# Two attention layers and a gated recurrent layer over 256 tokens

A Trainium2 kernel in raw Bass, and a series of changes to it. Each change is traced through the code, then its result is given.

The kernel runs two attention and feed-forward layers and a third layer with pooling, convolution and a linear recurrence over 256 tokens of width 1024. The sync queue streams weight slabs through the three places of `raw`; ScalarE and VectorE split each slab into `w_hi` and `w_lo`, and TensorE forms three products per tile into the banks of `ps`. The modulation vectors come from `ada_w`, whose parts are numbered m: VectorE multiplies each half of a part by a column of `c_act` and adds it into `ada_sum`, counting the halves in `ada_acc`. The first eight parts are loaded by the sync queue into `ada_raw` and into `raw` before the slabs need it, and later parts by the GpSimd queue. The queues are ordered against each other by explicit semaphores, such as `first_mods`, `slab_loaded`, `slab_hi`, `slab_lo` and `slab_done`.

## The inputs

The reference program's inputs, by name, type and shape:

~~~text
x: float32 [1, 256, 1024]
c: float32 [1, 1024]
rel_bias: float32 [32, 8]
ada_w: float32 [2, 1024, 6144]
ada_b: float32 [2, 6144]
norm_g: float32 [2, 4, 1024]
moba_w_qkv: float32 [1, 1024, 3072]
moba_w_o: float32 [1, 1024, 1024]
diff_w_qkv: float32 [1, 1024, 3072]
diff_w_o: float32 [1, 1024, 1024]
diff_lambda: float32 [1, 4, 64]
diff_subln_g: float32 [1, 128]
ffn_w_in: float32 [2, 1024, 5632]
ffn_w_out: float32 [2, 2816, 1024]
p_2: float32 [1, 1, 256, 256]
norm_mix_g_2: float32 [1, 1024]
w_in_2: float32 [1, 1024, 1536]
pool_w_2: float32 [1, 4, 128, 128]
pool_b_2: float32 [1, 4, 128]
pool_scale_2: float32 [1, 512]
conv_w_2: float32 [1, 4, 512]
conv_b_2: float32 [1, 512]
gate_a_w_2: float32 [1, 8, 64, 64]
gate_a_b_2: float32 [1, 8, 64]
gate_x_w_2: float32 [1, 8, 64, 64]
gate_x_b_2: float32 [1, 8, 64]
lru_L_2: float32 [1, 512]
w_out_2: float32 [1, 1024, 1024]
norm_mlp_g_2: float32 [1, 1024]
w_up_2: float32 [1, 1024, 4096]
w_down_2: float32 [1, 4096, 1024]
norm_ple_g_2: float32 [1, 1024]
w_ple_gate_2: float32 [1, 1024, 1024]
b_ple_gate_2: float32 [1, 1024]
w_ple_proj_2: float32 [1, 256, 1024]
norm_final_g_2: float32 [1024]
~~~

## The kernel

This version passes the check below. Parts that the changes do not touch are left out, as marked.

~~~python
import math
from contextlib import ExitStack
import numpy as np
import concourse.bass as bass
from concourse import mybir
F32 = mybir.dt.float32
F32R = mybir.dt.float32r
BF16 = mybir.dt.bfloat16
ACT = mybir.ActivationFunctionType
ALU = mybir.AluOpType
AX_X = mybir.AxisListType.X
P = 128
D = 1024
KT = D // P
S = 256
ST = S // P
DEPTH = 2
HEADS = 8
HD = D // HEADS
HALF = HD // 2
D_FF = -(-8 * D // (3 * 256)) * 256
N_BUCKETS = 32
MAX_EXACT = N_BUCKETS // 2
MAX_DISTANCE = 2048
EPS = 1e-6
NEG_INF = -1e30
LAMBDA_INIT = 0.8 - 0.6 * math.exp(-0.3 * 1)
D_MIX_HALF = D // 2
CT = D_MIX_HALF // P
POOL_WINDOWS = (2, 4, 8, 16)
MAX_WINDOW = max(POOL_WINDOWS)
CONV = 4
LRU_C = 8.0
LRU_BLOCK = 64
D_FF_2 = 4 * D
PLE = 256
RING = 3
SLAB = 2048
PAIRS = HEADS // 2
FF_CHUNKS = D_FF // 256
UP_CHUNKS = D_FF_2 // 256
PER_LAYER = 3 * PAIRS + KT // 2 + 3 * FF_CHUNKS
ATTN = [l * PER_LAYER for l in range(DEPTH)]
OPROJ = [a + 3 * PAIRS for a in ATTN]
FFN = [o + KT // 2 for o in OPROJ]
MIX_IN = DEPTH * PER_LAYER
MIX_OUT = MIX_IN + 6
MLP = MIX_OUT + 4
PLE_PROJ = MLP + 2 * UP_CHUNKS
PLE_GATE = PLE_PROJ + 1
N_SLABS = PLE_GATE + 4
SH_A, SC_A, G_A, SH_F, SC_F, G_F = range(6)
ADA_RING = 3
FLIP_BANKS = [4, 5, 6, 7, 3, 2]
MISC = 3
FF_ACC = [4, 5, 6, 7]
PROJ_BANKS = [1, 2, 4, 5]
OP_ACC = [sorted({0, 1, 2, 4, 7} - {(a + 3 * PAIRS - 1) % RING}) for a in ATTN]
ROW_C = 6 * DEPTH * KT
R_NORM, R_MIX, R_MLP, R_PLE, R_FINAL, R_PLE_B, R_CONV_W, R_CONV_B, R_GA_B = 0, 64, 72, 80, 88, 96, 104, 120, 124
N_VECTORS = 14
N_LATE = 6
LRUC_STEPS = 17
R_GX_B, R_L, R_POOL_B, R_POOL_S, R_SUBLN = 0, 4, 8, 12, 16
class Slab:
    def __init__(self, first, stride=0, i=0):
        self.first, self.stride, self.i = first, stride, i
    def __add__(self, k):
        return Slab(self.first + k, self.stride, self.i)
    @property
    def place(self):
        return self.first % RING
    @property
    def turn(self):
        return self.first // RING + (self.stride // RING) * self.i if self.stride else self.first // RING
    def plus(self, k):
        return self.first + k + self.stride * self.i if self.stride else self.first + k
def bucket(n):
    if n < MAX_EXACT:
        return n
    f = np.float32
    large = MAX_EXACT + int(np.log(f(n) / f(MAX_EXACT)) / f(math.log(MAX_DISTANCE / MAX_EXACT))
                            * f(N_BUCKETS - MAX_EXACT))
    return min(large, N_BUCKETS - 1)
def bucket_runs():
    runs, j = [], 0
    while j < S:
        b, e = bucket(S - 1 - j), j
        while e < S and bucket(S - 1 - e) == b:
            e += 1
        runs.append((j, e, b))
        j = e
    return runs
def build(nc, x, c, rel_bias, ada_w, ada_b, norm_g, moba_w_qkv, moba_w_o, diff_w_qkv, diff_w_o, diff_lambda,
          diff_subln_g, ffn_w_in, ffn_w_out, p_2, norm_mix_g_2, w_in_2, pool_w_2, pool_b_2, pool_scale_2,
          conv_w_2, conv_b_2, gate_a_w_2, gate_a_b_2, gate_x_w_2, gate_x_b_2, lru_L_2, w_out_2, norm_mlp_g_2,
          w_up_2, w_down_2, norm_ple_g_2, w_ple_gate_2, b_ple_gate_2, w_ple_proj_2, norm_final_g_2, out):
    V, A, T, G = nc.vector, nc.scalar, nc.tensor, nc.gpsimd
    ds = bass.ds
    LINE = 3 * P
    line_dram = nc.dram_tensor("bias_line", (HEADS, LINE), F32, kind="Internal").ap()
    with ExitStack() as ctx:
        def sb(name, shape, dt=F32):
            return ctx.enter_context(nc.sbuf_tensor(name, shape, dt))
        def sem(name):
            return ctx.enter_context(nc.semaphore(name))
        raw = sb("raw", [P, RING, SLAB])
        w_hi = sb("w_hi", [P, RING, SLAB], F32R)
        w_lo = sb("w_lo", [P, RING, SLAB], F32R)
        ada_raw = sb("ada_raw", [P, ADA_RING, 2, D])
        ada_sum = sb("ada_sum", [P, 3, D])
        xt = sb("xt", [P, KT, S])
        y = sb("y", [P, KT, S])
# ... lines 114 to 121 left out
        hid_lo = sb("hid_lo", [P, 2, S], F32R)
        qkv = sb("qkv", [P, 3, 2, S])
        bias = sb("bias", [P, HEADS, LINE])
        prob = sb("prob", [P, 4, LINE])
        pt = sb("pt", [P, 2, LINE])
        tabA = sb("tabA", [P, P])
# ... lines 128 to 153 left out
        inv_t = sb("inv_t", [P, MAX_WINDOW])
        lruc = sb("lruc", [P, 8, CT])
        rowsA, rowsB, rowsC = (hid[:].rearrange("p a b -> p (a b)")[:, n * P:(n + 1) * P] for n in range(3))
        def hidden_parts(chunk):
            at = slice(4 + 2 * (chunk - 1), 6 + 2 * (chunk - 1))
            return (hid_hi[:], hid_lo[:]) if chunk == 0 else (o_hi[:, at], o_lo[:, at])
        ada_hi, ada_lo = (o[:].rearrange("p a b -> p (a b)")[:, 0:D] for o in (o_hi, o_lo))
        small_w = qkv[:].rearrange("p a b c -> p (a b c)").rearrange("p (g t d) -> p g t d", g=3, t=CT)
        p_in = pt[:, :, 0:PLE]
        PADC = CONV - 1
        ul = prob[:].rearrange("p a b -> p (a b)")[:, 0:CT * (PADC + S)].rearrange("p (t s) -> p t s", t=CT)
        flat = ada_raw[:].rearrange("p a b c -> p (a b c)")
        view = lambda n: flat[:, n * CT * S:(n + 1) * CT * S].rearrange("p (t s) -> p t s", t=CT)
        xb, gate_r, gate_i, a_t, th, mult = (view(n) for n in range(6))
        bias_flat = bias[:].rearrange("p a b -> p (a b)")
        lru_h = bias_flat[:, 0:CT * S].rearrange("p (t s) -> p t s", t=CT)
        gelu_t = bias_flat[:, CT * S:2 * CT * S].rearrange("p (t s) -> p t s", t=CT)
        pool_d = bias_flat[:, 2 * CT * S:3 * CT * S].rearrange("p (t s) -> p t s", t=CT)
        PADW = MAX_WINDOW
        asum = ada_sum[:].rearrange("p a b -> p (a b)")
        win = [asum[:, n * 1280:n * 1280 + CT * (PADW + S)].rearrange("p (t s) -> p t s", t=CT) for n in range(2)]
        up = y[:].rearrange("p a b -> p (a b)")[:, 0:CT * (PADW + S)].rearrange("p (t s) -> p t s", t=CT)
        proj = bias[:].rearrange("p a b -> p (a b)")[:, 0:KT * S].rearrange("p (t s) -> p t s", t=KT)
        gate = silu_g
        out_tok = ada_raw[:, 0]
        x_tok = y[:].rearrange("p a b -> p (a b)").rearrange("p (t d) -> p t d", t=ST)
        ps = ctx.enter_context(nc.psum_tensor("ps", [P, 8, 512], F32))
        def acc(banks, t):
            return ps[:, banks[t // 2], (t % 2) * S:(t % 2) * S + S]
        slab_loaded = [sem(f"slab_loaded_{i}") for i in range(RING)]
        slab_hi, slab_lo, slab_done = sem("slab_hi"), sem("slab_lo"), sem("slab_done")
        first_mods = [sem(f"first_mods_{i}") for i in range(6)]
        ada_loaded = [sem(f"ada_loaded_{i}") for i in range(ADA_RING)]
        ada_acc, ada_reduced, mod_ready, gain_ready = (
            sem(n) for n in ("ada_acc", "ada_reduced", "mod_ready", "gain_ready"))
        c_pair_ready = sem("c_pair_ready")
        ada_hi_ready, ada_lo_ready = sem("ada_hi_ready"), sem("ada_lo_ready")
        rows_loaded, x_loaded = sem("rows_loaded"), sem("x_loaded")
        rowsA_loaded = sem("rowsA_loaded")
        ident_step, const_ready, diag_zero = sem("ident_step"), sem("const_ready"), sem("diag_zero")
        tab_turned, tab_ready, c_ready = sem("tab_turned"), sem("tab_ready"), sem("c_ready")
        rel_turned, rel_ready, line_zero, line_ready, line_stored, bias_loaded = (
            sem(n) for n in ("rel_turned", "rel_ready", "line_zero", "line_ready", "line_stored", "bias_loaded"))
        x_turned, x_ready, x_pool_ready, y_gained = (
            sem(n) for n in ("x_turned", "x_ready", "x_pool_ready", "y_gained"))
        sq_ready, sq_used, rms_ready, rstd_ready = (
            sem(n) for n in ("sq_ready", "sq_used", "rms_ready", "rstd_ready"))
# ... lines 201 to 215 left out
            sem(n) for n in ("mix_out", "conv_step", "gates_done", "gates_out", "lru_exp",
                             "lru_step", "lru_mult", "lru_scan"))
        pads_zero, pool_step, pool_done, pool_mm, pool_out, gelu_ready, lru_ready = (
            sem(n) for n in ("pads_zero", "pool_step", "pool_done", "pool_mm", "pool_out", "gelu_ready",
                             "lru_ready"))
        mix_hi, mix_ready = sem("mix_hi"), sem("mix_ready")
        p_turned, p_hi_ready, p_lo_ready = (sem(n) for n in ("p_turned", "p_hi_ready", "p_lo_ready"))
        proj_out, gate_scaled, gate_out, gate_mixed = (
            sem(n) for n in ("proj_out", "gate_scaled", "gate_out", "gate_mixed"))
        final_ready, final_turned, rms_turned, stored = (
            sem(n) for n in ("final_ready", "final_turned", "rms_turned", "stored"))
        out_act, out_dve, lru_in, inv_ready, rel_loaded, late_loaded = (
            sem(n) for n in ("out_act", "out_dve", "lru_in", "inv_ready", "rel_loaded", "late_loaded"))
        lam_loaded, bias_turned, bias_ready = sem("lam_loaded"), sem("bias_turned"), sem("bias_ready")
        def first_mod_place(m):
            if 3 <= m < 6:
                return raw[:, m - 3].rearrange("p (k n) -> p k n", k=2), first_mods[m % 6]
            return ada_raw[:, (m + 1) % ADA_RING], first_mods[m % 6]
        def wait_x(engine, update, b):
            if 1 <= update <= 4:
                if b < 2:
                    engine.wait_ge(x_pool_ready, 2 * (update - 1) + b + 1)
                else:
                    engine.wait_ge(x_ready, 2 + 2 * update + b - 1)
            else:
                engine.wait_ge(x_ready, (4 * update if update == 0 else 4 * update - 8) + b + 1)
        def cols(w, start):
            return w.rearrange("(k p) n -> p k n", p=P)[:, :, ds(start, 256)]
        def rows(w, j):
            return w.rearrange("(j k p) n -> p j k n", p=P, k=2)[:, ds(j, 1)].rearrange("p j k n -> p (j k) n")
        w_qkv = [moba_w_qkv[0], diff_w_qkv[0]]
        w_o = [moba_w_o[0], diff_w_o[0]]
        as_cols = lambda t: t.rearrange("p (k n) -> p k n", k=KT)
        as_rows = lambda t: t.rearrange("p (k n) -> p k n", k=2)
        def row_tiles(v):
            return v.rearrange("(t p) -> t p", p=P)
        block = ctx.enter_context(nc.Block())
        @block.sync
        def _(sp):
            def load(n, src, by_rows):
                if n.stride or n.first >= RING:
                    sp.wait_ge(slab_lo, n.plus(1 - RING))
                else:
                    sp.wait_ge(ada_acc, 2 * (n.first + 4))
                place = raw[:, n.place]
                sp.dma_start(as_rows(place) if by_rows else as_cols(place), src)\
                    .then_inc(slab_loaded[n.place], 16)
            sp.dma_start(rowsA[0:ROW_C, :], ada_b.rearrange("l (t p) -> (l t) p", p=P)).then_inc(rowsA_loaded, 16)
            sp.dma_start(rowsA[ROW_C:ROW_C + KT, :], row_tiles(c[0])).then_inc(rowsA_loaded, 16)
            sp.dma_start(rel_rows[:], rel_bias).then_inc(rel_loaded, 16)
            def first_mod(m):
                buffer, done = first_mod_place(m)
                if m >= 6:
                    sp.wait_ge(ada_acc, 2 * (m - 5))
                sp.dma_start(buffer, rows(ada_w[0][:, ds(m // 4 * D, D)], m % 4)).then_inc(done, 16)
            first_mod(0)
            first_mod(1)
            sp.dma_start(x_tok, x[0].rearrange("(t p) d -> p t d", p=P)).then_inc(x_loaded, 16)
            for m in range(2, 6):
                first_mod(m)
            vectors = (
                (rowsB, R_NORM, 4 * DEPTH * KT, norm_g.rearrange("l n (t p) -> (l n t) p", p=P)),
                (rowsB, R_MIX, KT, row_tiles(norm_mix_g_2[0])), (rowsB, R_MLP, KT, row_tiles(norm_mlp_g_2[0])),
                (rowsB, R_PLE, KT, row_tiles(norm_ple_g_2[0])), (rowsB, R_FINAL, KT, row_tiles(norm_final_g_2)),
                (rowsB, R_PLE_B, KT, row_tiles(b_ple_gate_2[0])),
                (rowsB, R_CONV_W, CONV * CT, conv_w_2[0].rearrange("k (t p) -> (k t) p", p=P)),
                (rowsB, R_CONV_B, CT, row_tiles(conv_b_2[0])),
                (rowsB, R_GA_B, CT, gate_a_b_2[0].rearrange("(t h) d -> t (h d)", h=2)),
                (rowsC, R_GX_B, CT, gate_x_b_2[0].rearrange("(t h) d -> t (h d)", h=2)),
                (rowsC, R_L, CT, row_tiles(lru_L_2[0])), (rowsC, R_POOL_B, CT, pool_b_2[0]),
                (rowsC, R_POOL_S, CT, row_tiles(pool_scale_2[0])), (rowsC, R_SUBLN, 1, diff_subln_g),
            )
            assert len(vectors) == N_VECTORS
            for dst, r, n, src in vectors:
                sp.dma_start(dst[r:r + n, :], src).then_inc(rows_loaded, 16)
            first_mod(6)
            first_mod(7)
            for l in range(DEPTH):
                for t in range(3):
                    load(Slab(ATTN[l] + t), cols(w_qkv[l], t * D), False)
                with sp.Fori(1, PAIRS) as j:
                    for t in range(3):
                        load(Slab(ATTN[l] + t, 3, j), cols(w_qkv[l], j * 256 + t * D), False)
                for j in range(KT // 2):
                    load(Slab(OPROJ[l] + j), rows(w_o[l], j), True)
                load(Slab(FFN[l]), cols(ffn_w_in[l], 0), False)
                load(Slab(FFN[l] + 1), cols(ffn_w_in[l], D_FF), False)
                with sp.Fori(0, FF_CHUNKS - 1) as j:
                    n = Slab(FFN[l] + 2, 3, j)
                    load(n, cols(ffn_w_in[l], j * 256 + 256), False)
                    load(n + 1, cols(ffn_w_in[l], j * 256 + (D_FF + 256)), False)
                    load(n + 2, rows(ffn_w_out[l], j), True)
                load(Slab(FFN[l] + 3 * FF_CHUNKS - 1), rows(ffn_w_out[l], FF_CHUNKS - 1), True)
                if l == 0:
                    sp.dma_start(lam_in[:], bass.AP(diff_lambda.tensor, 0, [[0, P], [HALF, 4], [1, HALF]]))\
                        .then_inc(lam_loaded, 16)
            sp.wait_ge(diag_zero, 1)
            late = [(p_in, p_2[0, 0].rearrange("(t p) d -> p t d", p=P)),
                    (small_w[:, 2], pool_w_2[0].rearrange("g c d -> c g d"))]
            for g, w in enumerate((gate_a_w_2, gate_x_w_2)):
                for hh in range(2):
                    at = slice(hh * LRU_BLOCK, (hh + 1) * LRU_BLOCK)
                    late.append((small_w[at, g, :, at], w[0].rearrange("(t h) i j -> h i t j", h=2)[hh]))
            assert len(late) == N_LATE
            for dst, src in late:
                sp.dma_start(dst, src).then_inc(late_loaded, 16)
            for s, col in enumerate((512, 768, 0, 256, 1024, 1280)):
                load(Slab(MIX_IN + s), cols(w_in_2[0], col), False)
            for j in range(KT // 2):
                load(Slab(MIX_OUT + j), rows(w_out_2[0], j), True)
            load(Slab(MLP), cols(w_up_2[0], 0), False)
            with sp.Fori(0, (UP_CHUNKS - 1) // 3) as i:
                for c3 in range(3):
                    n = Slab(MLP + 1 + 2 * c3, 6, i)
                    load(n, cols(w_up_2[0], i * 768 + 256 * (c3 + 1)), False)
                    load(n + 1, rows(w_down_2[0], i * 3 + c3), True)
            load(Slab(MLP + 2 * UP_CHUNKS - 1), rows(w_down_2[0], UP_CHUNKS - 1), True)
            load(Slab(PLE_PROJ), rows(w_ple_proj_2[0], 0), True)
            for j in range(4):
                load(Slab(PLE_GATE + j), cols(w_ple_gate_2[0], 256 * j), False)
            for t in range(ST):
                sp.wait_ge(out_act, t + 1)
                sp.wait_ge(out_dve, t + 1)
                sp.dma_start(out[0, t * P:(t + 1) * P, :], out_tok[:, t]).then_inc(stored, 16)
            sp.wait_ge(stored, 16 * ST)
        @block.gpsimd
        def _(pool):
            def load_ada(l, kp, col, place, need):
                pool.wait_ge(ada_acc, need)
                pool.dma_start(ada_raw[:, place], rows(ada_w[l][:, ds(col, D)], kp)).then_inc(ada_loaded[place], 16)
            G.memset(ident[:], 0.0).then_inc(ident_step, 1)
            pool.wait_ge(ident_step, 1)
            G.affine_select(out=ident[:], in_=ident[:], compare_op=ALU.not_equal, fill=1.0, base=0,
                            pattern=[[-1, P]], channel_multiplier=1).then_inc(ident_step, 1)
            G.memset(flip[:], 0.0).then_inc(ident_step, 1)
            pool.wait_ge(ident_step, 3)
            G.affine_select(out=flip[:], in_=flip[:], compare_op=ALU.not_equal, fill=1.0, base=1 - P,
                            pattern=[[1, P]], channel_multiplier=1).then_inc(ident_step, 1)
            G.memset(line[:], NEG_INF).then_inc(line_zero, 1)
            pool.wait_ge(line_zero, 1)
            pool.wait_ge(rel_ready, 1)
            for a, b, k in bucket_runs():
                last = G.tensor_copy(line[:, a:b], rel_t[:, k:k + 1].to_broadcast([HEADS, b - a]))
            last.then_inc(line_ready, 1)
            pool.wait_ge(line_ready, 1)
            pool.dma_start(line_dram, line[:]).then_inc(line_stored, 16)
            pool.wait_ge(line_stored, 16)
            for first, at, width in ((0, 0, S), (P, S, P)):
                src = bass.AP(line_dram.tensor, first, [[1, P], [LINE, HEADS], [1, width]])
                pool.dma_start(bias[:, :, at:at + width], src).then_inc(bias_loaded, 16)
            for t in range(MAX_WINDOW):
                last = G.memset(inv_t[:, t:t + 1], 1.0 / (t + 1))
            last.then_inc(inv_ready, 1)
            with pool.Fori(0, PAIRS) as j:
                for c3 in range(3):
                    load_ada(0, j, (G_A + c3) * D, c3, j * 6 + 2 * (8 + c3 - 2))
            def add_y_pairs(i):
                for b in range(2):
                    pair = slice(2 * b, 2 * b + 2)
                    pool.wait_ge(y_scaled, 4 * i + b + 1)
                    G.tensor_tensor(xt[:, pair], xt[:, pair], y[:, pair], ALU.add).then_inc(x_pool_ready, 1)
            for m in range(20, 24):
                load_ada(0, m % 4, G_F * D, (m + 1) % 3, 2 * (m - 2))
            add_y_pairs(0)
            with pool.Fori(0, 5) as i:
                for kp in range(4):
                    load_ada(1, kp, i * D, (kp + 1) % 2, i * 8 + 2 * (24 + kp - 1))
            add_y_pairs(1)
            with pool.Fori(0, PAIRS) as j:
                load_ada(1, j, G_F * D, 2, j * 2 + 2 * 44)
            pool.wait_ge(o_ready, DEPTH * PAIRS)
            G.memset(qkv[:], 0.0).then_inc(diag_zero, 1)
            add_y_pairs(2)
            add_y_pairs(3)
        @block.tensor
        def _(pe):
            def three(out_ap, hi_s, lo_s, hi_m, lo_m, start, stop):
                T.matmul(out_ap, hi_s, hi_m, start=start, stop=False, skip_group_check=True)
                T.matmul(out_ap, hi_s, lo_m, start=False, stop=False, skip_group_check=True)
                return T.matmul(out_ap, lo_s, hi_m, start=False, stop=stop, skip_group_check=True)
            def col_slab(n, h_base=None, norm=None):
                pe.wait_ge(slab_lo, n.plus(1))
                wh, wl = as_cols(w_hi[:, n.place]), as_cols(w_lo[:, n.place])
                for k in range(KT):
                    if h_base is not None:
                        pe.wait_ge(h_ready, h_base + k + 1)
                    for o in range(2):
                        cs = slice(o * P, o * P + P)
                        last = three(ps[:, n.place, o * S:(o + 1) * S], wh[:, k, cs], wl[:, k, cs],
                                     h_hi[:, k], h_lo[:, k], k == 0 and o == 0, k == KT - 1)
                    if k == KT - 1:
                        last.then_inc(slab_done, 1)
                    if norm is not None and k in (3, 5, 7):
                        sum_pair(norm, (k - 3) // 2, y)
                if norm is not None:
                    sum_pair(norm, 3, y)
            def v_slab(n):
                pe.wait_ge(slab_lo, n.plus(1))
                wh, wl = as_cols(w_hi[:, n.place]), as_cols(w_lo[:, n.place])
                for k in range(KT):
                    for t in range(ST):
                        ts = slice(t * P, t * P + P)
                        last = three(ps[:, n.place, t * 256:(t + 1) * 256], h_hi[:, k, ts], h_lo[:, k, ts],
                                     wh[:, k], wl[:, k], k == 0 and t == 0, k == KT - 1)
                last.then_inc(slab_done, 1)
            def row_slab(n, banks, hi, lo, first, final, norm=None, meanwhile=None):
                pe.wait_ge(slab_lo, n.plus(1))
                wh, wl = as_rows(w_hi[:, n.place]), as_rows(w_lo[:, n.place])
                for t in range(KT):
                    cs = slice(t * P, t * P + P)
# ... lines 426 to 430 left out
                    if final and t % 2 == 1 and t < KT - 1:
                        last.then_inc(acc_done, 1)
                        if norm is not None and t > 1:
                            sum_pair(norm, t // 2 - 1)
                last.then_inc(slab_done, 1)
                if norm is not None:
                    sum_pair(norm, 2)
                    sum_pair(norm, 3)
            def sum_pair(norm, b, squares=None):
                pe.wait_ge(sq_ready, 4 * norm + b + 1)
                for o in range(2):
                    tile = sq[:, b % 2, o] if squares is None else squares[:, 2 * b + o]
                    last = T.matmul(ps[:, MISC, 0:S], ones[:], tile, start=b == 0 and o == 0,
                                    stop=b == 3 and o == 1, skip_group_check=True)
                last.then_inc(sq_used, 1)
            def sum_squares(norm):
                for b in range(KT // 2):
                    sum_pair(norm, b)
            def reduce_mods(bank, slots, first=0):
                for s in range(first, slots):
                    for t in range(KT):
                        last = T.matmul(ps[:, bank, s * KT + t:s * KT + t + 1], ada_sum[:, s, t * P:(t + 1) * P],
                                        ones[:, 0:1], start=True, stop=True)
                last.then_inc(ada_reduced, 1)
            def clear_acc(banks):
                for b in banks:
                    T.matmul(ps[:, b], zeros[:, 0:P], zeros[:], start=True, stop=True, skip_group_check=True)
            def keep_warm(bank, n):
                for _ in range(n):
                    T.matmul(ps[:, bank], zeros[:, 0:P], zeros[:], start=True, stop=True, skip_group_check=True)
# ... lines 461 to 482 left out
            pe.wait_ge(rel_ready, 1)
            pe.wait_ge(ada_acc, 2 * 4)
            reduce_mods(1, 1)
            pe.wait_ge(tab_ready, 3)
            pe.wait_ge(ada_acc, 2 * 8)
            reduce_mods(0, 2, 1)
            pe.wait_ge(ident_step, 4)
# ... lines 490 to 492 left out
            def flip_bias(blocks):
                for b in blocks:
                    T.matmul(ps[:, FLIP_BANKS[b]], flip[:], bias_flat[:, b * 512:(b + 1) * 512], start=True,
                             stop=True).then_inc(bias_turned, 1)
            flip_bias(range(3))
            for l in range(DEPTH):
                units = 1 + l
                def turn_probs(pairs, banks):
                    pe.wait_ge(p_ready, pairs)
                    for hh in range(2):
                        u, b = hh * units, banks[hh]
                        T.transpose(ps[:, b, 0:P], prob[:, u, S:S + P], ident[:])
                        T.transpose(ps[:, b, P:2 * P], prob[:, u, 0:P], ident[:])
                        last = T.transpose(ps[:, b, 2 * P:3 * P], prob[:, u, P:2 * P], ident[:])
                    last.then_inc(pt_done, 1)
# ... lines 508 to 518 left out
                def head_squares(pairs):
                    pe.wait_ge(head_sq, pairs)
                    T.matmul(ps[:, MISC], ones[:], silu_g[:].rearrange("p a b -> p (a b)"), start=True, stop=True)\
                        .then_inc(head_sum, 1)
# ... lines 523 to 558 left out
                for j in range(KT // 2):
                    if j == 2:
                        turn_probs(pairs, (5, 6))
                        attend(pairs)
                        if l == 0:
                            pe.wait_ge(ada_acc, 2 * 20)
                            reduce_mods(5, 3)
                        else:
                            pe.wait_ge(ada_acc, 2 * 48)
                            reduce_mods(5, 1)
                            head_squares(PAIRS)
# ... lines 570 to 577 left out
                def reduce_tile(t):
                    ts, to = slice(t * P, (t + 1) * P), ps[:, MISC, 2 * t:2 * t + 2]
                    T.matmul(to, ada_hi[:, ts], ones_r[:], start=True, stop=False, skip_group_check=True)
                    last = T.matmul(to, ada_lo[:, ts], ones_r[:], start=False, stop=True, skip_group_check=True)
                    if t == KT - 1:
                        last.then_inc(ada_reduced, 1)
                def down(n, chunks, parts, final=False, meanwhile=None):
                    pe.wait_ge(hid_lo_ready, chunks)
                    row_slab(n, FF_ACC, *hidden_parts(parts), False, final, 3 + 4 * l if final else None,
                             meanwhile)
                col_slab(Slab(FFN[l]), 8 * (2 * l + 1))
                col_slab(Slab(FFN[l] + 1))
                if l == 0:
                    pe.wait_ge(ada_acc, 2 * 24)
                    reduce_mods(MISC, 1)
                with pe.Fori(0, (FF_CHUNKS - 1) // 2) as i:
# ... lines 594 to 685 left out
        def _(act):
            def split_hi(n):
                if n.first >= N_SLABS:
                    return
                act.wait_ge(slab_loaded[n.place], n.turn * 16 + 16)
                if n.stride or n.first >= RING:
                    act.wait_ge(slab_done, n.plus(1 - RING))
                A.activation(w_hi[:, n.place], raw[:, n.place], ACT.Copy).then_inc(slab_hi, 1)
            def norm(k, src, wait, after=None):
                A.preload_act_table(ACT.Sqrt)
# ... lines 696 to 705 left out
            def norm_x(k, update):
                norm(k, lambda b: xt[:, 2 * b:2 * b + 2], lambda b: wait_x(act, update, b))
            def norm_y(k, i, banks, slab, gains, gains_done):
                def gained(b):
                    if b == 0:
                        act.wait_ge(gain_ready, gains_done)
                    for t in (2 * b, 2 * b + 1):
                        last = A.activation(y[:, t], acc(banks, t), ACT.Copy, scale=gains[:, t:t + 1])
                    last.then_inc(y_gained, 1)
                def complete(b):
                    if b < 3:
                        act.wait_ge(acc_done, 3 * i + b + 1)
                    else:
                        act.wait_ge(slab_done, slab + 1)
# ... lines 720 to 754 left out
            def bias_out(blocks):
                for b in blocks:
                    act.wait_ge(bias_turned, b + 1)
                    A.activation(bias_flat[:, b * 512:(b + 1) * 512], ps[:, FLIP_BANKS[b]], ACT.Copy)\
                        .then_inc(bias_ready, 1)
            bias_out(range(3))
            for l in range(DEPTH):
# ... lines 762 to 770 left out
                def copy_turned(pairs, banks):
                    act.wait_ge(pt_done, pairs)
                    both = slice(banks[0], banks[1] + 1, banks[1] - banks[0])
                    A.activation(pt[:], ps[:, both, 0:LINE], ACT.Copy).then_inc(pt_ready, 1)
# ... lines 775 to 782 left out
                def heads_rms(j):
                    act.wait_ge(head_sum, j)
                    A.activation(sq[:, 0], ps[:, MISC], ACT.Sqrt, bias=eps[:, 0:1], scale=1.0 / HD)\
                        .then_inc(head_rms, 1)
                def heads_hi(j, at):
                    act.wait_ge(head_norm, j)
                    A.activation(o_hi[:, at], hid[:], ACT.Copy).then_inc(o_hi_ready, 1)
                def pair(j, n, first):
# ... lines 791 to 796 left out
                    act.wait_ge(slab_done, n.plus(2))
                    A.activation(qkv[:, 1], ps[:, (n + 1).place], ACT.Copy).then_inc(qkv_out, 1)
                    if l == 0 and first:
                        bias_out(range(3, 6))
# ... lines 801 to 807 left out
                    act.wait_ge(slab_done, n.plus(3))
                    A.activation(qkv[:, 2], ps[:, (n + 2).place], ACT.Copy).then_inc(qkv_out, 1)
                    if l and not first:
                        heads_hi(j, ds(2 * j - 2, 2))
# ... lines 812 to 828 left out
                def gated(n):
                    act.wait_ge(slab_done, n.plus(1))
                    A.activation(silu_g[:], ps[:, n.place], ACT.Silu).then_inc(silu_ready, 1)
                def hidden_hi(chunk, parts):
                    act.wait_ge(hid_ready, chunk)
                    A.activation(hidden_parts(parts)[0], hid[:], ACT.Copy).then_inc(hid_hi_ready, 1)
# ... lines 835 to 840 left out
                with act.Fori(0, (FF_CHUNKS - 1) // 2) as i:
                    for c2 in range(2):
# ... lines 843 to 846 left out
                        if l == 0 and c2 == 1:
                            act.wait_ge(ada_acc, i * 8 + 2 * 28)
                            act.wait_ge(ada_reduced, i + 4)
                            A.activation(ada_hi, ada_sum[:, 0], ACT.Copy).then_inc(ada_hi_ready, 1)
                        split_hi(n + 4)
                        hidden_hi(i * 2 + (FF_CHUNKS * l + c2 + 2), 1 - c2)
# ... lines 853 to 896 left out
            def squared(chunk, parts):
                act.wait_ge(relu_ready, chunk - H0)
                act.wait_ge(hid_lo_ready, chunk - 1)
                A.activation(hid[:], silu_g[:], ACT.Square).then_inc(hid_ready, 1)
                act.wait_ge(hid_ready, chunk)
                A.activation(hidden_parts(parts)[0], hid[:], ACT.Copy).then_inc(hid_hi_ready, 1)
# ... lines 903 to 912 left out
            def projection_out():
                for b, bank in enumerate(PROJ_BANKS):
                    if b < 3:
                        act.wait_ge(acc_done, 3 * 6 + b + 1)
                    else:
                        act.wait_ge(slab_done, PLE_PROJ + 1)
                    A.activation(proj[:, 2 * b:2 * b + 2], ps[:, bank], ACT.Copy).then_inc(proj_out, 1)
# ... lines 920 to 939 left out
            act.wait_ge(sq_used, 4 * 12)
            A.activation(rms[:], ps[:, MISC, 0:S], ACT.Sqrt, bias=eps[:, 0:1], scale=1.0 / D).then_inc(rms_ready, 1)
            act.wait_ge(final_turned, 4)
            act.wait_ge(rstd_ready, 12)
            for t in range(ST):
                A.activation(out_tok[:, t, 0:512], ps[:, 4 + 2 * t], ACT.Copy, scale=rstd_tok[:, t:t + 1])\
                    .then_inc(out_act, 1)
        @block.vector
        def _(dve):
            def split_lo(n):
                if n.first >= N_SLABS:
                    return
                dve.wait_ge(slab_hi, n.plus(1))
                V.tensor_tensor(w_lo[:, n.place], raw[:, n.place], w_hi[:, n.place].bitcast(F32),
                                ALU.subtract).then_inc(slab_lo, 1)
            def ada(m, place, count, slot, scalars, fresh, buffer=None, loaded=None):
                buffer = ada_raw[:, place] if buffer is None else buffer
                dve.wait_ge(loaded or ada_loaded[place], count)
                for k in range(2):
                    if fresh and k == 0:
                        V.tensor_scalar(ada_sum[:, slot], buffer[:, k], scalars[k], None, ALU.mult)\
                            .then_inc(ada_acc, 1)
                    else:
                        dve.wait_ge(ada_acc, m * 2 + k)
                        V.scalar_tensor_tensor(out=ada_sum[:, slot], in0=buffer[:, k], scalar=scalars[k],
                                               in1=ada_sum[:, slot], op0=ALU.mult, op1=ALU.add)\
                            .then_inc(ada_acc, 1)
            def c_cols(kp):
                return [c_act[:, 2 * kp + k:2 * kp + k + 1] for k in range(2)]
            def ada_static(m, slot):
                place = (m + 1) % ADA_RING
                if m < 8:
                    buffer, loaded = first_mod_place(m)
                    ada(m, place, 32 if m >= 6 else 16, slot, c_cols(m % 4), m % 4 == 0, buffer, loaded)
                else:
                    ada(m, place, 16 * ((m + 1) // 3 - 2), slot, c_cols(m % 4), m % 4 == 0)
            def mod(g, bank, s):
                V.tensor_tensor(mods[:, g], ps[:, bank, s * KT:(s + 1) * KT], tabA[:, g * KT:(g + 1) * KT], ALU.add)\
                    .then_inc(mod_ready, 1)
            def gain_of(i):
                l, k = i // 4, i % 4
                g = 6 * l + (SC_A, G_A, SC_F, G_F)[k]
                dve.wait_ge(mod_ready, g + 1)
                V.scalar_tensor_tensor(out=gain[:, i], in0=mods[:, g], scalar=1.0 if k % 2 == 0 else 0.0,
                                       in1=tabB[:, R_NORM + i * KT:R_NORM + (i + 1) * KT], op0=ALU.add,
                                       op1=ALU.mult).then_inc(gain_ready, 1)
            def inverse_rms(k):
                dve.wait_ge(rms_ready, k + 1)
                V.reciprocal(rstd[:], rms[:]).then_inc(rstd_ready, 1)
                dve.wait_ge(rstd_ready, k + 1)
            def h_input(k, i, gains, shift, inverted=False):
                if not inverted:
                    inverse_rms(k)
                def low(t):
                    dve.wait_ge(h_hi_ready, 8 * i + t + 1)
                    if shift is None:
                        V.tensor_tensor(h_lo[:, t], y[:, t], h_hi[:, t].bitcast(F32), ALU.subtract)\
                            .then_inc(h_ready, 1)
# ... lines 998 to 1007 left out
            def raw_low(i, t, gains):
                dve.wait_ge(h_hi_ready, 8 * i + t + 1)
                V.scalar_tensor_tensor(out=h_lo[:, t], in0=xt[:, t], scalar=gains[:, t:t + 1],
                                       in1=h_hi[:, t].bitcast(F32), op0=ALU.mult, op1=ALU.subtract)\
                    .then_inc(h_ready, 1)
            rstd_pair = rstd[:].rearrange("p (o s) -> p o s", o=1).to_broadcast([P, 2, S])
            def bank(n):
                return ps[:, n.place].rearrange("p (o s) -> p o s", o=2)
            def bank_done(b, sums, slab):
                if b < 3:
                    dve.wait_ge(acc_done, 3 * sums + b + 1)
                else:
                    dve.wait_ge(slab_done, slab + 1)
# ... lines 1021 to 1066 left out
            for l in range(DEPTH):
                units = 1 + l
                def biased(pairs, h0):
# ... lines 1070 to 1086 left out
                    U = 2 * units
                    V.tensor_reduce(sums[:, 0, 0:U], prob[:, 0:U, 0:S], AX_X, ALU.max)
                    V.tensor_reduce(sums[:, 1, 0:U], prob[:, 0:U, S:S + P], AX_X, ALU.max).then_inc(s_max, 1)
                    dve.wait_ge(s_max, pairs)
                    V.tensor_scalar(maxes[:, :, 0:U], sums[:, :, 0:U], -1.0, None, ALU.mult).then_inc(s_negmax, 1)
                def normalised(pairs, j):
                    U = 2 * units
# ... lines 1094 to 1128 left out
                def heads_normalised(j):
                    dve.wait_ge(head_rms, j)
                    V.reciprocal(sq[:, 1], sq[:, 0]).then_inc(head_rstd, 1)
                    dve.wait_ge(head_rstd, j)
                    V.scalar_tensor_tensor(out=hid[:], in0=hid[:], scalar=subln[:, 0:1], in1=sq[:, 1],
                                           op0=ALU.mult, op1=ALU.mult).then_inc(head_norm, 1)
                def pair(j, n, first):
                    pairs = j + PAIRS * l
                    split_lo(n + 2)
                    V.tensor_copy(c_pair[:], c_act[:, ds(2 * j, 2)]).then_inc(c_pair_ready, 1)
                    dve.wait_ge(c_pair_ready, pairs + 1)
                    cs = [c_pair[:, k:k + 1] for k in range(2)]
                    def step_ada(c3):
                        if l == 0:
                            ada(j * 3 + (8 + c3), c3, j * 16 + 16, c3, cs, first)
                        elif c3 == 0:
                            ada(j + 44, 2, j * 16 + 16 * 6, 0, cs, first)
# ... lines 1146 to 1187 left out
                def hidden(n, chunk):
                    dve.wait_ge(silu_ready, chunk)
                    dve.wait_ge(slab_done, n.plus(2))
                    if not isinstance(chunk, int) or chunk > 1:
                        dve.wait_ge(hid_lo_ready, chunk - 1)
                    V.tensor_tensor(hid[:], silu_g[:], ps[:, (n + 1).place].rearrange("p (o s) -> p o s", o=2),
                                    ALU.mult).then_inc(hid_ready, 1)
                def hidden_lo(chunk, parts):
                    hi, lo = hidden_parts(parts)
                    dve.wait_ge(hid_hi_ready, chunk)
                    V.tensor_tensor(lo, hid[:], hi.bitcast(F32), ALU.subtract)\
                        .then_inc(hid_lo_ready, 1)
# ... lines 1200 to 1214 left out
                        def step_ada(kp):
                            ada(i * 4 + (24 + kp), (kp + 1) % 2, i * 32 + 16 * (6 + kp // 2 + kp % 2), 0,
                                c_cols(kp), kp == 0)
# ... lines 1218 to 1251 left out
                if l == 0:
# ... lines 1253 to 1260 left out
                    def step(ins):
                        done[0] += 1
                        ins.then_inc(lruc_step, 1)
                        dve.wait_ge(lruc_step, done[0])
                    u, s1, s2, q = lruc[:, 2], lruc[:, 3], lruc[:, 4], lruc[:, 5]
                    step(V.tensor_scalar(s1, u, 2.0, None, ALU.add))
# ... lines 1267 to 1285 left out
            def branch(s, dst):
                dve.wait_ge(slab_done, MIX_IN + s + 1)
                V.tensor_tensor(dst, bank(n + s), rstd_pair, ALU.mult).then_inc(mix_out, 1)
# ... lines 1289 to 1373 left out
            def rectified(n, chunk):
                dve.wait_ge(slab_done, n.plus(1))
                dve.wait_ge(hid_ready, chunk - 1)
                V.scalar_tensor_tensor(out=silu_g[:], in0=bank(n), scalar=0.0, in1=rstd_pair, op0=ALU.max,
                                       op1=ALU.mult).then_inc(relu_ready, 1)
            def squared_lo(chunk, parts):
                hi, lo = hidden_parts(parts)
                dve.wait_ge(hid_hi_ready, chunk)
                V.tensor_tensor(lo, hid[:], hi.bitcast(F32), ALU.subtract).then_inc(hid_lo_ready, 1)
# ... lines 1383 to 1420 left out
_INS = ['x', 'c', 'rel_bias', 'ada_w', 'ada_b', 'norm_g', 'moba_w_qkv', 'moba_w_o', 'diff_w_qkv', 'diff_w_o',
# ... lines 1422 to 1425 left out
def kernel(**inputs):
# ... lines 1427 to 1430 left out
    for name in _INS:
        a = np.ascontiguousarray(inputs[name])
        arrays[f"in_{name}"] = a
        args.append(nc.dram_tensor(f"in_{name}", a.shape, mybir.dt.from_np(a.dtype), kind="ExternalInput").ap())
    args.append(nc.dram_tensor("out_x", (1, S, D), F32, kind="ExternalOutput").ap())
# ... lines 1436 to 1438 left out
~~~

## The check

Each version is built for the chip and then run in the instruction-level simulator with its race detector on. The run must end, and the outputs must be finite and agree with the reference within bounds. A version can fail by a data race (a PSUM bank conflict among them), a semaphore race, a deadlock, NaN or inf, wrong values, a read of memory that it has not written, or a refusal by the build. The simulator fills memory that was never written with NaN and refuses most reads of bytes that still belong to an earlier tile.

## Change 1, to the kernel above

~~~diff
--- before.py
+++ after.py
@@ -288,8 +288,6 @@
             assert len(vectors) == N_VECTORS
             for dst, r, n, src in vectors:
                 sp.dma_start(dst[r:r + n, :], src).then_inc(rows_loaded, 16)
-            first_mod(6)
-            first_mod(7)
             for l in range(DEPTH):
                 for t in range(3):
                     load(Slab(ATTN[l] + t), cols(w_qkv[l], t * D), False)
~~~

The change removes the calls `first_mod(6)` and `first_mod(7)`, which the sync queue issued between the row vectors and the first slab loads. Two things are to be checked: whether `first_mods[0]` and `first_mods[1]` reach the count of 32 that `ada_static` awaits for m of 6 and 7, and whether `ada_acc` reaches every count that the slab loads and `load_ada` await.

Load and wait both take their semaphore from `first_mods[m % 6]`, so index 0 serves m = 0 and m = 6, and index 1 serves m = 1 and m = 7. Each call of `first_mod` adds 16 once. With the two calls gone, indices 0 and 1 end at 16, from `first_mod(0)` and `first_mod(1)`. `ada_static` asks for 32 at m = 6, so VectorE stops at that wait, and everything behind it in its queue stops too.

`ada_acc` has then counted two halves for each of m = 0 to 5, which is 12. The slab loads ask for 8, 10 and 12 and go out. On the GpSimd queue `load_ada` at `j` = 0 asks for 12 at place 0, which passes, and for 14 at place 1, which does not. TensorE's `pe.wait_ge(ada_acc, 2 * 8)` cannot be met either.

`slab_lo` is raised by VectorE in `split_lo`, so it stops growing and the sync queue's later loads stop on it. VectorE waits for a DMA that the sync queue has no instruction to issue, while the other queues wait for VectorE: a deadlock.

Verdict: it deadlocks.

Result: the version deadlocked.

~~~text
DeadlockException: Deadlock detected!
simulate(): machine quiescent with 17 timeline(s) still parked — deadlock:
  core 0 I-4288: parked on SemWait { wait: SyncWait { sync_type: semaphore, id: 145, ant_name: Some("h_norm"), wait_mode: sem_ge_imm, wait_value: Some(1), wait_reg: None }, receive_overhead_ns: 8 }
  core 0 I-4290: parked on DeviceAcquire { device: Engine { engine: Activation, component: WAIT_STAGE }, role: OTHER, parts: DeviceParts { mask: 65535, mode: 0 } }
  core 0 I-4292: parked on DeviceAcquire { device: Engine { engine: Activation, component: WAIT_STAGE }, role: OTHER, parts: DeviceParts { mask: 65535, mode: 0 } }
  core 0 I-4294: parked on DeviceAcquire { device: Engine { engine: Activation, component: WAIT_STAGE }, role: OTHER, parts: DeviceParts { mask: 65535, mode: 0 } }
[cut]
~~~

## Change 2, to the kernel above

~~~diff
--- before.py
+++ after.py
@@ -166,6 +166,8 @@
         view = lambda n: flat[:, n * CT * S:(n + 1) * CT * S].rearrange("p (t s) -> p t s", t=CT)
         xb, gate_r, gate_i, a_t, th, mult = (view(n) for n in range(6))
         bias_flat = bias[:].rearrange("p a b -> p (a b)")
+        flat_qkv = qkv[:].rearrange("p a b c -> p (a b c)")
+        flat_prob = prob[:].rearrange("p a b -> p (a b)")
         lru_h = bias_flat[:, 0:CT * S].rearrange("p (t s) -> p t s", t=CT)
         gelu_t = bias_flat[:, CT * S:2 * CT * S].rearrange("p (t s) -> p t s", t=CT)
         pool_d = bias_flat[:, 2 * CT * S:3 * CT * S].rearrange("p (t s) -> p t s", t=CT)
@@ -182,7 +184,7 @@
             return ps[:, banks[t // 2], (t % 2) * S:(t % 2) * S + S]
         slab_loaded = [sem(f"slab_loaded_{i}") for i in range(RING)]
         slab_hi, slab_lo, slab_done = sem("slab_hi"), sem("slab_lo"), sem("slab_done")
-        first_mods = [sem(f"first_mods_{i}") for i in range(6)]
+        first_mods = [sem(f"first_mods_{i}") for i in range(8)]
         ada_loaded = [sem(f"ada_loaded_{i}") for i in range(ADA_RING)]
         ada_acc, ada_reduced, mod_ready, gain_ready = (
             sem(n) for n in ("ada_acc", "ada_reduced", "mod_ready", "gain_ready"))
@@ -228,9 +230,14 @@
             sem(n) for n in ("out_act", "out_dve", "lru_in", "inv_ready", "rel_loaded", "late_loaded"))
         lam_loaded, bias_turned, bias_ready = sem("lam_loaded"), sem("bias_turned"), sem("bias_ready")
         def first_mod_place(m):
-            if 3 <= m < 6:
-                return raw[:, m - 3].rearrange("p (k n) -> p k n", k=2), first_mods[m % 6]
-            return ada_raw[:, (m + 1) % ADA_RING], first_mods[m % 6]
+            if m == 0:
+                return bias_flat[:, 0:D], bias_flat[:, D:2 * D]
+            if m == 1:
+                return flat_qkv[:, 0:D], flat_prob[:, 0:D]
+            if m < 5:
+                return raw[:, 4 - m, 0:D], raw[:, 4 - m, D:2 * D]
+            place = (m + 1) % ADA_RING
+            return ada_raw[:, place, 0], ada_raw[:, place, 1]
         def wait_x(engine, update, b):
             if 1 <= update <= 4:
                 if b < 2:
@@ -256,7 +263,7 @@
                 if n.stride or n.first >= RING:
                     sp.wait_ge(slab_lo, n.plus(1 - RING))
                 else:
-                    sp.wait_ge(ada_acc, 2 * (n.first + 4))
+                    sp.wait_ge(ada_acc, 2 * (5 - n.first))
                 place = raw[:, n.place]
                 sp.dma_start(as_rows(place) if by_rows else as_cols(place), src)\
                     .then_inc(slab_loaded[n.place], 16)
@@ -264,14 +271,13 @@
             sp.dma_start(rowsA[ROW_C:ROW_C + KT, :], row_tiles(c[0])).then_inc(rowsA_loaded, 16)
             sp.dma_start(rel_rows[:], rel_bias).then_inc(rel_loaded, 16)
             def first_mod(m):
-                buffer, done = first_mod_place(m)
-                if m >= 6:
-                    sp.wait_ge(ada_acc, 2 * (m - 5))
-                sp.dma_start(buffer, rows(ada_w[0][:, ds(m // 4 * D, D)], m % 4)).then_inc(done, 16)
+                part = rows(ada_w[0][:, ds(m // 4 * D, D)], m % 4)
+                for k, buffer in enumerate(first_mod_place(m)):
+                    sp.dma_start(buffer, part[:, k]).then_inc(first_mods[m], 16)
             first_mod(0)
             first_mod(1)
             sp.dma_start(x_tok, x[0].rearrange("(t p) d -> p t d", p=P)).then_inc(x_loaded, 16)
-            for m in range(2, 6):
+            for m in range(2, 8):
                 first_mod(m)
             vectors = (
                 (rowsB, R_NORM, 4 * DEPTH * KT, norm_g.rearrange("l n (t p) -> (l n t) p", p=P)),
@@ -288,8 +294,6 @@
             assert len(vectors) == N_VECTORS
             for dst, r, n, src in vectors:
                 sp.dma_start(dst[r:r + n, :], src).then_inc(rows_loaded, 16)
-            first_mod(6)
-            first_mod(7)
             for l in range(DEPTH):
                 for t in range(3):
                     load(Slab(ATTN[l] + t), cols(w_qkv[l], t * D), False)
@@ -361,6 +365,7 @@
             pool.dma_start(line_dram, line[:]).then_inc(line_stored, 16)
             pool.wait_ge(line_stored, 16)
             for first, at, width in ((0, 0, S), (P, S, P)):
+                pool.wait_ge(ada_acc, 2)
                 src = bass.AP(line_dram.tensor, first, [[1, P], [LINE, HEADS], [1, width]])
                 pool.dma_start(bias[:, :, at:at + width], src).then_inc(bias_loaded, 16)
             for t in range(MAX_WINDOW):
@@ -952,16 +957,19 @@
                 dve.wait_ge(slab_hi, n.plus(1))
                 V.tensor_tensor(w_lo[:, n.place], raw[:, n.place], w_hi[:, n.place].bitcast(F32),
                                 ALU.subtract).then_inc(slab_lo, 1)
-            def ada(m, place, count, slot, scalars, fresh, buffer=None, loaded=None):
-                buffer = ada_raw[:, place] if buffer is None else buffer
-                dve.wait_ge(loaded or ada_loaded[place], count)
+            def ada(m, place, count, slot, scalars, fresh, first_halves=None):
+                halves = first_halves or (ada_raw[:, place, 0], ada_raw[:, place, 1])
+                if first_halves:
+                    dve.wait_ge(first_mods[m], 32)
+                else:
+                    dve.wait_ge(ada_loaded[place], count)
                 for k in range(2):
                     if fresh and k == 0:
-                        V.tensor_scalar(ada_sum[:, slot], buffer[:, k], scalars[k], None, ALU.mult)\
+                        V.tensor_scalar(ada_sum[:, slot], halves[k], scalars[k], None, ALU.mult)\
                             .then_inc(ada_acc, 1)
                     else:
                         dve.wait_ge(ada_acc, m * 2 + k)
-                        V.scalar_tensor_tensor(out=ada_sum[:, slot], in0=buffer[:, k], scalar=scalars[k],
+                        V.scalar_tensor_tensor(out=ada_sum[:, slot], in0=halves[k], scalar=scalars[k],
                                                in1=ada_sum[:, slot], op0=ALU.mult, op1=ALU.add)\
                             .then_inc(ada_acc, 1)
             def c_cols(kp):
@@ -969,8 +977,7 @@
             def ada_static(m, slot):
                 place = (m + 1) % ADA_RING
                 if m < 8:
-                    buffer, loaded = first_mod_place(m)
-                    ada(m, place, 32 if m >= 6 else 16, slot, c_cols(m % 4), m % 4 == 0, buffer, loaded)
+                    ada(m, place, 0, slot, c_cols(m % 4), m % 4 == 0, first_mod_place(m))
                 else:
                     ada(m, place, 16 * ((m + 1) // 3 - 2), slot, c_cols(m % 4), m % 4 == 0)
             def mod(g, bank, s):
~~~

The change loads the first eight `ada_w` parts as separate halves into `bias`, `qkv`, `prob`, `raw` and `ada_raw`, with one `first_mods` semaphore per part and new `ada_acc` waits. Two things are to be checked: whether `bias`, `qkv` and `prob` get their next writes only after `ada` has read parts 0 and 1, and whether the count `2 * (5 - n.first)` covers the part held in each place of `raw`.

`first_mod(0)` fills `bias_flat[:, 0:2048]`, and `first_mod(1)` fills the first 1024 elements of `qkv` and of `prob`. Each part's two DMAs add 16 each to its own semaphore, `ada` awaits 32, and its two reads bring `ada_acc` to 2 * (m + 1). The GpSimd queue awaits 2 before it writes `bias`, so part 0 has landed and been read. The printed copies into `qkv` await `slab_done`. That count needs slab 0, whose load awaits an `ada_acc` of 10, beyond part 1's 4; `slab_loaded`, `slab_hi`, `slab_lo` and `slab_done` carry the order onward. By the printed softmax lines `prob` holds attention scores, which are formed from the q and k slabs, so its write comes later still.

Parts 2, 3 and 4 go to `raw[:, 4 - m]`, so place n holds m = 4 - n and is free at 2 * (5 - n). This is the new expression exactly: 10, 8 and 6 for slabs 0, 1 and 2.

Parts 5, 6 and 7 occupy `ada_raw` places 0, 1 and 2. The first `load_ada` calls await 12, 14 and 16 there, which are the counts after those parts are read.

Verdict: it passes the check.

Result: the version passed the check.

## Change 3, on top of change 2

~~~diff
--- before.py
+++ after.py
@@ -263,7 +263,7 @@
                 if n.stride or n.first >= RING:
                     sp.wait_ge(slab_lo, n.plus(1 - RING))
                 else:
-                    sp.wait_ge(ada_acc, 2 * (5 - n.first))
+                    sp.wait_ge(ada_acc, 2 * (n.first + 4))
                 place = raw[:, n.place]
                 sp.dma_start(as_rows(place) if by_rows else as_cols(place), src)\
                     .then_inc(slab_loaded[n.place], 16)
~~~

The change sets the `ada_acc` count awaited before each of the first three slab loads to `2 * (n.first + 4)` in place of `2 * (5 - n.first)`. Two things are to be checked: whether the waits for slabs 1 and 2 cover the reads of m = 3 and m = 2 in `raw`, and whether slab 0's load into `raw[:, 0]` starts only after `ada` has read m = 4 there.

In the version it starts from, `first_mod_place` sends m = 2, 3 and 4 to `raw[:, 4 - m]`: place 2 holds m = 2, place 1 holds m = 3 and place 0 holds m = 4. `ada` raises `ada_acc` twice per part, so these parts have been read at 6, 8 and 10. The changed expression awaits 8, 10 and 12 for slabs 0, 1 and 2. Slab 1 asks for 10 where 8 is enough, and slab 2 asks for 12 where 6 is enough, so both of those places are covered.

Slab 0 asks for 8, and place 0 is free only at 10. It is the first `ada_acc` wait on the sync queue, since `first_mod` there holds none, so no earlier line supplies the missing two. At 8 VectorE has finished m = 3. Its wait for 32 on `first_mods[4]` can still be open, with both halves of m = 4 in flight.

The slab's DMA then writes `raw[:, 0]` without order against the DMAs of m = 4, and without order against the reads that follow them. Issue order on the sync queue does not settle which write lands last, so slab 0 or part 4 can be corrupted.

Verdict: it fails with a data race.

Result: the version failed with a data race.

~~~text
RaceCondition: Single-core race (core 0)
WRITE(raw) without proper synchronization with prior op WRITE(raw) that updates first_mods_4 to 16, but this WRITE only waited on first_mods_4 >= 0. Both are SDMA packets (numbered per (queue, engine) ring, over the whole run, in the order their producers registered them): prior is packets on HWDGE queue of SP (qSPDynamicHW) engines 0,1,2,3,4,5,6,7,8,9,10,11,12,13,14,15 (#12 on engine 0); current is packets on HWDGE queue of SP (qSPDynamicHW) engines 0,1,2,3,4,5,6,7,8,9,10,11,12,13,14,15 (#34 on engine 0): same ring (engine 0), but no packet from #12 up to (not including) #34 carries DMB or WB [cut]
[cut]
~~~
